# A change to a kernel

A Trainium2 kernel in raw Bass for eight cores. Each change is traced through the code before it is run; then its result is given, and at the end why.

## The inputs

From the reference program:

~~~python
D_MODEL = 1024
BATCH = 8
SEQ = 2048
DEPTH = 1
DEC_BATCH = 128
DEC_SEQ = 8
PAST_LEN = 16384
MIX_WIDTH = D_MODEL
A_WIDTH = MIX_WIDTH // 2
B_WIDTH = MIX_WIDTH - A_WIDTH
H_A = 4
DK_A = A_WIDTH // H_A
DV_A = A_WIDTH // H_A
H_B = 4
DK_B = B_WIDTH // H_B
DV_B = B_WIDTH // H_B
IN_WIDTH = 4 * A_WIDTH + 4 * B_WIDTH
D_FF = 2816
CONV_W = 3
CHUNK = 64
ROPE_BASE = 10000.0
EPS = 1e-6
F32 = jnp.float32
def setup_inputs(seed: int = 0) -> dict:
    key = jax.random.key(seed)
    ks = jax.random.split(key, 20)
    nrm = jax.random.normal
    return {
        "x_prompt": nrm(ks[0], (BATCH, SEQ, D_MODEL), F32),
        "x_sample": nrm(ks[1], (DEC_BATCH, DEC_SEQ, D_MODEL), F32),
        "state_hgrn": 0.3 * nrm(ks[2], (DEPTH, DEC_BATCH, H_A, DK_A, DV_A), F32),
        "state_ret": 0.3 * nrm(ks[3], (DEPTH, DEC_BATCH, H_B, DK_B, DV_B), F32),
        "state_conv": nrm(ks[4], (DEPTH, DEC_BATCH, CONV_W - 1, 2 * D_FF), F32),
        "w_norm1": 1.0 + 0.02 * nrm(ks[5], (DEPTH, D_MODEL), F32),
        "w_in": nrm(ks[6], (DEPTH, D_MODEL, IN_WIDTH), F32) * D_MODEL ** -0.5,
        "hgrn_lb": 0.1 * nrm(ks[7], (DEPTH + 1, A_WIDTH), F32),
        "hgrn_norm_w": 1.0 + 0.02 * nrm(ks[8], (DEPTH, DV_A), F32),
        "ret_norm_w": 1.0 + 0.02 * nrm(ks[9], (DEPTH, DV_B), F32),
        "w_out": nrm(ks[10], (DEPTH, MIX_WIDTH, D_MODEL), F32) * MIX_WIDTH ** -0.5,
        "w_norm2": 1.0 + 0.02 * nrm(ks[11], (DEPTH, D_MODEL), F32),
        "w_ffn_in": nrm(ks[12], (DEPTH, D_MODEL, 2 * D_FF), F32) * D_MODEL ** -0.5,
        "conv_w": nrm(ks[13], (DEPTH, CONV_W, 2 * D_FF), F32) * CONV_W ** -0.5,
        "conv_b": 0.02 * nrm(ks[14], (DEPTH, 2 * D_FF), F32),
        "w_ffn_out": nrm(ks[15], (DEPTH, D_FF, D_MODEL), F32) * D_FF ** -0.5,
        "w_norm_f": 1.0 + 0.02 * nrm(ks[16], (D_MODEL,), F32),
    }
~~~

## The kernel

This version passes the check below. Parts that the changes do not touch are left out, as marked.

~~~python
import contextlib
import numpy as np
import ml_dtypes
import concourse.bass as bass
import concourse.mybir as mybir
from concourse.bass_utils import run_bass_kernel_spmd
F32 = mybir.dt.float32
BF16 = mybir.dt.bfloat16
AF = mybir.ActivationFunctionType
ALU = mybir.AluOpType
AX = mybir.AxisListType
EPS = 1e-6
NT = 17
DFF = 2816
PAST_LEN = 16384
GAM = [1.0 - 2.0 ** (-5 - h) for h in range(4)]
FA, QA, RQ, RK, VA, VB, GA, GB = range(8)
WIN_COLS = [512, 0, 2048, 2560, 1024, 3072, 1536, 3584]
class Mem:
    def __init__(self, nc, base=16640, limit=229312):
        self.nc, self.off, self.limit, self.n = nc, base, limit, 0
    def alloc(self, name, shape, dtype):
        off = (self.off + 31) // 32 * 32
        self.n += 1
        t = self.nc.alloc_sbuf_tensor_at("%s_%d" % (name, self.n), list(shape), dtype, offset=off)
        self.off = off + int(np.prod(shape[1:])) * mybir.dt.size(dtype)
        assert self.off <= self.limit, (name, self.off, self.limit)
        return t
class Own:
    def __init__(self, sem):
        self.sem, self.n = sem, 0
    def mark(self, ins):
        ins.then_inc(self.sem, 1)
        self.n += 1
        return self.n
def build_program():
    nc = bass.Bass("TRN2", target_bir_lowering=False)
    def din(name, shape, dt=F32):
        return nc.dram_tensor(name, list(shape), dt, kind="ExternalInput").ap()
    def dout(name, shape, dt=F32):
        return nc.dram_tensor(name, list(shape), dt, kind="ExternalOutput").ap()
# ... lines 42 to 61 left out
    x1_d = nc.dram_tensor("x1s", [NT, 128, 1024], F32).ap()
    h2_d = nc.dram_tensor("h2s", [16, 128, 1024], BF16).ap()
    mem = Mem(nc)
    x1_off = mem.off + 4096
    X = [mem.alloc("X", [128, 1024], F32) for _ in range(4)]
# ... lines 67 to 74 left out
    E = [mem.alloc("E", [128, 8], F32) for _ in range(2)]
    ES = mem.alloc("ES", [128, 4, 16], F32)
# ... lines 77 to 80 left out
    S = nc.alloc_sbuf_tensor_at("S", [128, 8, 128], F32, offset=s_off)
# ... lines 82 to 167 left out
    PS = nc.alloc_psum_tensor("ps", [128, 4096], F32)
    PSb16 = PS[:].bitcast(BF16)
    def bank(i):
        return PS[:, i * 512:(i + 1) * 512]
    def quarter(i, h):
        return PS[:, i * 512 + h * 128:i * 512 + (h + 1) * 128]
    def bankb(i):
        return PSb16[:, i * 1024:(i + 1) * 1024]
    def eighthb(i, k):
        return PSb16[:, i * 1024 + k * 128:i * 1024 + (k + 1) * 128]
    def heads(ap, n=4):
        return ap.rearrange("p (h d) -> p h d", h=n)
    def over(ap, n):
        return ap.rearrange("p (h o) -> p h o", o=1).broadcast_to([128, n, 128])
    def rows(ap, n):
        return ap.rearrange("p (o d) -> p o d", o=1).broadcast_to([128, n, 128])
# ... lines 184 to 188 left out
    def tile_of(i):
        return 16 if i == 0 else i - 1
    def pos(k):
        return 0 if k == 16 else k + 1
    def par(i):
        return 1 if i == 0 else 0
    def gset(i):
        return 2 if i == 0 else (i - 1) % 2
    def xslot(k):
        return (17 if k == 16 else k + 1) % 4
    UNITS = {i: [i - 1] for i in range(1, 17)}
    STEP = {u: i for i in UNITS for u in UNITS[i]}
    def units(i):
        return UNITS[i] if i in UNITS else []
    def units_thru(i):
        return sum(len(UNITS[j]) for j in UNITS if j <= i)
    def first(i):
        return i if i < 3 else 0
    def t1bank(i):
        return (S0, S1, O1)[i] if i < 3 else S0
    def fbank(i):
        return (A, B, C)[i] if i < 3 else A
    def qbank(i):
        return (D, O0, O1)[i] if i < 3 else D
    def rqbank(i):
        return (A, C, O0)[i] if i < 3 else B
    def vabank(i):
        return (S0, S1)[i] if i < 2 else A
    def vbbank(i):
        return (S0, S1)[i] if i < 2 else B
    def gabank(i):
        return (C, D)[i] if i < 2 else C
    def gbbank(i):
        return (O0, O1)[i] if i < 2 else A
    def kTbank(i):
        return B if i < 2 else D
    def qkbank(i):
        return A if i < 2 else B
    def ogbank(k):
        return O1
    def sample_ft(st_, c):
        n = 22 * (st_ - 1) + c
        return 2 * (n // 3) + n % 3 if n >= 0 and n % 3 < 2 else -1
    def sample_pair(st_, c):
        n = 22 * (st_ - 1) + c
        return n // 3 if n >= 0 and n % 3 == 2 else -1
    DOWN = [[0, 1, 2, 3], [4, 5, 6, 7], [8, 9, 10, 11], [12, 16, 13, 14, 15]]
    DORD = [n for tl in DOWN for n in tl]
    XS2 = (2, 3, 0)
    with contextlib.ExitStack() as stack:
        def sem(name):
            return stack.enter_context(nc.semaphore(name))
        l_small, l_tab, l_convw, l_cbf, l_idf = sem("l_small"), sem("l_tab"), sem("l_convw"), sem("l_cbf"), sem("l_idf")
        l_x = [sem("l_x%d" % i) for i in range(4)]
        l_rope = [sem("l_rope%d" % i) for i in range(3)]
        l_win = [sem("l_win%d" % i) for i in range(8)]
        l_wout, l_wnf = sem("l_wout"), sem("l_wnf")
        l_wfi = [sem("l_wfi%d" % i) for i in range(10)]
        l_wfo = [sem("l_wfo%d" % i) for i in range(3)]
        l_sin, o_sin = [sem("l_sin%d" % i) for i in range(2)], [sem("o_sin%d" % i) for i in range(2)]
        l_sc, o_sc = [sem("l_sc%d" % i) for i in range(2)], [sem("o_sc%d" % i) for i in range(2)]
        o_x1 = [sem("o_x1_%d" % i) for i in range(4)]
        o_h2, l_h2, o_s, o_nc = sem("o_h2"), sem("l_h2"), sem("o_s"), sem("o_nc")
        l_r = [sem("l_r%d" % i) for i in range(3)]
        o_y = [sem("o_y%d" % i) for i in range(3)]
        own_a, own_d, own_p = sem("own_a"), sem("own_d"), sem("own_p")
        p_init, d_cst, a_cst = sem("p_init"), sem("d_cst"), sem("a_cst")
        a_sq, p_rs, a_xn, t_xn, d_hT = sem("a_sq"), sem("p_rs"), sem("a_xn"), sem("t_xn"), sem("d_hT")
        t_f, t_q, t_rk, t_va, t_vb, t_ga, t_gb = (sem("t_f"), sem("t_q"), sem("t_rk"), sem("t_va"), sem("t_vb"),
                                                  sem("t_ga"), sem("t_gb"))
        a_th, a_ff, a_kk, d_qT, d_kT, d_rope, p_rp = (sem("a_th"), sem("a_ff"), sem("a_kk"), sem("d_qT"), sem("d_kT"),
                                                      sem("d_rope"), sem("p_rp"))
        t_kT, t_qk, a_ktok, a_qk = sem("t_kT"), sem("t_qk"), sem("a_ktok"), sem("a_qk")
        a_va, a_vb, a_ga, a_gb = sem("a_va"), sem("a_vb"), sem("a_ga"), sem("a_gb")
        t_rq, t_q32, d_q32 = sem("t_rq"), sem("t_q32"), sem("d_q32")
        t_sc, d_scm = sem("t_sc"), sem("d_scm")
        t_o, t_u, d_S, p_S, p_Sb = sem("t_o"), sem("t_u"), sem("d_S"), sem("p_S"), sem("p_Sb")
        a_osq, d_mv, p_mv, p_nm, a_on, d_og = (sem("a_osq"), sem("d_mv"), sem("p_mv"), sem("p_nm"), sem("a_on"),
                                               sem("d_og"))
        t_og, a_ogT, t_y, d_x1 = sem("t_og"), sem("a_ogT"), sem("t_y"), sem("d_x1")
        a_sq2, p_rs2, a_xn2, t_xn2, d_h2 = sem("a_sq2"), sem("p_rs2"), sem("a_xn2"), sem("t_xn2"), sem("d_h2")
        a_sinb, d_qz, d_vb, t_so, a_so, t_us, d_us, p_sn, a_sn = (
            sem("a_sinb"), sem("d_qz"), sem("d_vb"), sem("t_so"), sem("a_so"), sem("t_us"), sem("d_us"), sem("p_sn"),
            sem("a_sn"))
        t_up, a_cv, a_cy, d_cv, p_cv, a_sgl, p_act = (sem("t_up"), sem("a_cv"), sem("a_cy"), sem("d_cv"), sem("p_cv"),
                                                      sem("a_sgl"), sem("p_act"))
        t_us2, p_ext, a_ext, a_cvs, d_cvs, p_nc, a_sgs, d_acs = (sem("t_us2"), sem("p_ext"), sem("a_ext"), sem("a_cvs"),
                                                                 sem("d_cvs"), sem("p_nc"), sem("a_sgs"), sem("d_acs"))
        t_dn, d_dn, a_ysq, p_yrs, d_y = sem("t_dn"), sem("d_dn"), sem("a_ysq"), sem("p_yrs"), sem("d_y")
        block = stack.enter_context(nc.Block())
        def sync(e):
            def load_x(i):
                e.dma_start(out=X[i % 4][:], in_=x_d[tile_of(i % 17) * 128:tile_of(i % 17) * 128 + 128, :]
                            ).then_inc(l_x[i % 4], 16)
            def load_rope(i):
                e.dma_start(out=rope[i % 3][:].rearrange("p a c -> p (a c)"), in_=rope_d[tile_of(i)]
                            ).then_inc(l_rope[i % 3], 16)
            def load_sin(u):
                if u >= 2:
                    e.wait_ge(o_sin[u % 2], 16 * (u // 2))
                c = 1024 * (u % 2)
                e.dma_start(out=Sin[u % 2][:].rearrange("p j v -> p (j v)"), in_=ss_d[u // 2, :, c:c + 1024]
                            ).then_inc(l_sin[u % 2], 16)
            def store_sin(u):
                c = 1024 * (u % 2)
                if u < 8:
                    e.wait_ge(p_sn, u + 1)
                else:
                    e.wait_ge(a_sn, u - 7)
                e.dma_start(out=nss_d[u // 2, :, c:c + 1024], in_=Sin[u % 2][:].rearrange("p j v -> p (j v)")
                            ).then_inc(o_sin[u % 2], 16)
            n_x1 = [0] * 4
            def store_x1(k):
                e.wait_ge(d_x1, k + 1)
                e.dma_start(out=x1_d[k], in_=X[xslot(k)][:]).then_inc(o_x1[xslot(k)], 16)
                n_x1[xslot(k)] += 1
            def store_h2(k):
                if 4 <= k < 16:
                    e.wait_ge(d_h2, k + 1)
                    e.dma_start(out=h2_d[k], in_=h2st[:].rearrange("p k t -> p (k t)")).then_inc(o_h2, 16)
            load_x(0)
            e.dma_start(out=small[:], in_=small_d).then_inc(l_small, 16)
            e.dma_start(out=cbf[:], in_=cbf_d).then_inc(l_cbf, 16)
            load_x(1)
            load_x(2)
            e.dma_start(out=tab[:], in_=tab_d).then_inc(l_tab, 16)
            for i in range(3):
                load_rope(i)
            load_sin(0)
            load_sin(1)
            e.dma_start(out=idf[:], in_=idf_d).then_inc(l_idf, 16)
            load_x(3)
            e.dma_start(out=convw[:], in_=convw_d).then_inc(l_convw, 16)
            e.wait_ge(d_rope, 1)
            load_rope(3)
            for i in range(2, 17):
                k1 = i - 3
                if k1 >= 0:
                    store_x1(k1)
                for u in units(i - 1):
                    store_sin(u)
                if i + 2 <= 17:
                    if k1 >= 0:
                        e.wait_ge(a_xn2, k1 + 1)
                        e.wait_ge(o_x1[xslot(k1)], 16 * n_x1[xslot(k1)])
                    else:
                        e.wait_ge(a_xn, 1)
                    load_x(i + 2)
                if i + 2 <= 16:
                    e.wait_ge(d_rope, i)
                    load_rope(i + 2)
                for u in units(i - 1):
                    if u + 2 <= 15:
                        load_sin(u + 2)
                if k1 >= 0:
                    store_h2(k1)
            store_x1(14)
            for u in units(16):
                store_sin(u)
            store_h2(14)
            e.wait_ge(p_S, 16)
            for h in range(8):
                e.dma_start(out=nhp_d[h] if h < 4 else nrp_d[h - 4], in_=S[:, h, :]).then_inc(o_s, 16)
            store_x1(15)
            store_h2(15)
            store_x1(16)
            e.wait_ge(o_s, 16 * 8)
            e.dma_start(out=wnf[:], in_=wnf_d).then_inc(l_wnf, 16)
            def load_sc(q):
                if q >= 2:
                    e.wait_ge(o_sc[q % 2], 16 * (q // 2))
                e.dma_start(out=scR[q % 2][:].rearrange("p f r -> p (f r)"), in_=sc_d[:, q * 128:(q + 1) * 128]
                            ).then_inc(l_sc[q % 2], 16)
            def store_sc(q):
                e.wait_ge(p_nc, 4 * (q + 1))
                e.dma_start(out=ncs_d[:, q * 128:(q + 1) * 128], in_=scR[q % 2][:].rearrange("p f r -> p (f r)")
                            ).then_inc(o_sc[q % 2], 16)
            e.wait_ge(a_xn2, 17)
            e.wait_ge(o_x1[1], 16 * 5)
            load_sc(0)
            load_sc(1)
            def load_r(r):
                if r < 3:
                    k = 13 + r
                    e.wait_ge(a_xn2, k + 1)
                    e.wait_ge(o_x1[XS2[r]], 16 * n_x1[XS2[r]])
                else:
                    e.wait_ge(o_y[r % 3], 16 * (r // 3))
                n = DORD[r]
                e.wait_ge(o_x1[xslot(n)], 16 * n_x1[xslot(n)])
                e.dma_start(out=X[XS2[r % 3]][:], in_=x1_d[n]).then_inc(l_r[r % 3], 16)
            for r in range(3):
                load_r(r)
            r = 0
            for s in range(4):
                for q in ((), range(3), range(3, 7), range(7, 11))[s]:
                    store_sc(q)
                    if q + 2 < 11:
                        load_sc(q + 2)
                if s < 3:
                    e.wait_ge(t_up, 44 * (s + 1))
                    e.wait_ge(o_h2, 16 * 12)
                    e.dma_start(out=h2T[:].rearrange("p n k t -> p n (k t)"),
                                in_=h2_d[4 * s + 4:4 * s + 8].rearrange("n p f -> p n f")).then_inc(l_h2, 16)
                if s == 3:
                    e.wait_ge(a_cy, 176)
                    e.dma_start(out=ncp_d, in_=carry[:, 0].rearrange("p f r -> p (f r)")).then_inc(o_nc, 16)
                for n in DOWN[s]:
                    e.wait_ge(d_y, r + 1)
                    e.dma_start(out=y_d[n * 128:(n + 1) * 128, :], in_=X[XS2[r % 3]][:]).then_inc(o_y[r % 3], 16)
                    if r + 3 < NT:
                        load_r(r + 3)
                    r += 1
            for i in range(2):
                e.wait_ge(o_sin[i], 16 * 8)
                e.wait_ge(o_sc[i], 16 * (6 - i))
            for i in range(3):
                e.wait_ge(o_y[i], 16 * ((NT - i + 2) // 3))
            e.wait_ge(o_nc, 16)
        def pool(e):
            own = Own(own_p)
            def load_win(m):
                e.dma_start(out=Win[:, m].rearrange("p k n -> p (k n)"), in_=w_in_d[m], max_dma_last_dim=8192
                            ).then_inc(l_win[m], 16)
            def load_wfi(m):
                e.dma_start(out=Wfi[:, 2 * m:2 * m + 2].rearrange("p c k a f -> p c (k a f)"),
                            in_=w_fi_d[:, 2 * m + 2:2 * m + 4], max_dma_last_dim=8192).then_inc(l_wfi[m + 1], 16)
            def load_wfo(j, ca, cb):
                e.dma_start(out=Wfo[:, ca:cb], in_=w_fo_d[:, ca:cb], max_dma_last_dim=8192).then_inc(l_wfo[j], 16)
            def rs0(i):
                e.wait_ge(a_sq, i + 1)
                k = own.mark(e.tensor_scalar(out=cst[:, 16 + i:17 + i], in0=cst[:, 13 + i:14 + i], scalar1=1.0 / 1024, scalar2=EPS,
                                             op0=ALU.mult, op1=ALU.add))
                e.wait_ge(own_p, k)
                e.tensor_tensor(out=cst[:, 19 + i:20 + i], in0=cst[:, 16 + i:17 + i], in1=mhalf, op=ALU.pow).then_inc(p_rs, 1)
            load_win(FA)
            load_win(QA)
            e.memset(zeros[:], 0.0)
            k = own.mark(e.memset(cst[:, 12:13], -0.5))
            e.wait_ge(own_p, k)
            load_win(RQ)
            load_win(RK)
            rs0(0)
            load_win(VA)
            rs0(1)
            load_win(VB)
            rs0(2)
            load_win(GA)
            load_win(GB)
            e.memset(S[:].rearrange("p h v -> p (h v)"), 0.0)
            for h in range(4):
                e.memset(E[0][:, 4 + h:5 + h], float(GAM[h] ** 128))
                e.memset(E[1][:, 4 + h:5 + h], float(GAM[h] ** 128))
            e.memset(qz[0][:], 0.0)
            e.memset(qz[1][:], 0.0).then_inc(p_init, 1)
            e.dma_start(out=Wout[:].rearrange("p k n -> p (k n)"), in_=w_out_d, max_dma_last_dim=8192).then_inc(l_wout, 16)
            def rsx(i):
                e.wait_ge(a_sq, i + 1)
                k = own.mark(e.tensor_scalar(out=st[:, 1:2], in0=st[:, 0:1], scalar1=1.0 / 1024, scalar2=EPS, op0=ALU.mult,
                                             op1=ALU.add))
                e.wait_ge(own_p, k)
                e.tensor_tensor(out=st[:, 2:3], in0=st[:, 1:2], in1=mhalf, op=ALU.pow).then_inc(p_rs, 1)
            def rs2(k_):
                e.wait_ge(a_sq2, k_ + 1)
                k = own.mark(e.tensor_scalar(out=st[:, 5:6], in0=st[:, 4:5], scalar1=1.0 / 1024, scalar2=EPS, op0=ALU.mult,
                                             op1=ALU.add))
                e.wait_ge(own_p, k)
                e.tensor_tensor(out=st[:, 6:7], in0=st[:, 5:6], in1=mhalf, op=ALU.pow).then_inc(p_rs2, 1)
            def rp(i):
                e.wait_ge(d_rope, i + 1)
                if i >= 1:
                    e.wait_ge(t_qk, i)
                if i >= 2:
                    e.wait_ge(t_u, i - 1)
                e.tensor_tensor(out=qtok[:], in0=rt[0][:, 0:4], in1=rt[1][:, 0:4], op=ALU.add)
                e.tensor_tensor(out=ktok[par(i)][:, 4:8], in0=rt[0][:, 4:8], in1=rt[1][:, 4:8], op=ALU.add).then_inc(p_rp, 1)
            def mvp(k):
                m = mv[k % 2]
                e.wait_ge(d_mv, k + 1)
                e.tensor_tensor(out=m[:, 32:40], in0=m[:, 24:32], in1=mhalf.broadcast_to([128, 8]), op=ALU.pow).then_inc(p_mv, 1)
                e.wait_ge(p_mv, k + 1)
                e.tensor_tensor(out=m[:, 40:44], in0=m[:, 4:8], in1=m[:, 36:40], op=ALU.mult).then_inc(p_nm, 1)
            def Ssc(k):
                e.wait_ge(d_S, k + 1)
                e.tensor_tensor(out=S[:], in0=S[:], in1=over(E[k % 2][:], 8), op=ALU.mult).then_inc(p_S, 1)
                if k < 15:
                    e.wait_ge(p_S, k + 1)
                    e.wait_ge(t_o, k + 1)
                    e.tensor_copy(out=Sb[:], in_=S[:]).then_inc(p_Sb, 1)
            def esc(u):
                h, j = u // 2, 8 * (u % 2)
                if h < 4:
                    e.wait_ge(d_us, u + 1)
                    e.tensor_tensor(out=Sin[u % 2][:], in0=Sin[u % 2][:], in1=over(ES[:, h, j:j + 8], 8), op=ALU.mult
                                    ).then_inc(p_sn, 1)
            rp(0)
            rp(1)
            for i in range(2, 17):
                k, k1 = i - 2, i - 3
                for u in units(i - 1):
                    esc(u)
                if i == 16:
                    e.wait_ge(t_f, 17)
                    load_wfi(FA)
                if i + 1 <= 16:
                    rsx(i + 1)
                if k1 >= 0:
                    rs2(k1)
                Ssc(k)
                if i == 16:
                    e.wait_ge(t_q, 17)
                    load_wfi(QA)
                    load_wfi(RQ)
                    load_wfi(RK)
                rp(i)
                mvp(k)
                if i == 4:
                    e.wait_ge(d_q32, 1)
                    e.dma_start(out=W01[:].rearrange("p c k a f -> p c (k a f)"), in_=w_fi_d[:, 0:2], max_dma_last_dim=8192
                                ).then_inc(l_wfi[0], 16)
                if i == 16:
                    for m, t in ((VA, t_va), (VB, t_vb), (GA, t_ga), (GB, t_gb)):
                        e.wait_ge(t, 17)
                        load_wfi(m)
            def tail(c):
                if c == 2:
                    Ssc(15)
                    rs2(14)
                    mvp(15)
                elif c == 4:
                    mvp(16)
                elif c == 6:
                    rs2(15)
                elif c == 8:
                    e.wait_ge(t_o, 16)
                    e.wait_ge(t_u, 16)
                    load_wfo(0, 0, 6)
                elif c == 9:
                    e.wait_ge(t_y, 34)
                    e.dma_start(out=Wfi[:, 16:20].rearrange("p c k a f -> p c (k a f)"), in_=w_fi_d[:, 18:22],
                                max_dma_last_dim=8192).then_inc(l_wfi[9], 16)
                    e.wait_ge(d_og, 17)
                    load_wfo(1, 6, 13)
                elif c == 10:
                    rs2(16)
                elif c == 13:
                    e.wait_ge(t_xn2, 17)
                    e.wait_ge(o_h2, 16 * 12)
                    load_wfo(2, 13, 22)
            def yrs(r):
                e.wait_ge(a_ysq, r + 1)
                k = own.mark(e.tensor_scalar(out=st[:, 9:10], in0=st[:, 8:9], scalar1=1.0 / 1024, scalar2=EPS, op0=ALU.mult,
                                             op1=ALU.add))
                e.wait_ge(own_p, k)
                if r >= 2:
                    e.wait_ge(d_y, r - 1)
                e.tensor_tensor(out=st[:, 10 + r % 2:11 + r % 2], in0=st[:, 9:10], in1=mhalf, op=ALU.pow).then_inc(p_yrs, 1)
            r = 0
            e.wait_ge(l_convw, 16)
            e.wait_ge(t_us, 32)
            def carried(s):
                w0, w1 = convw[:, 0:44], convw[:, 44:88]
                cold = carry[:, s % 2]
                e.wait_ge(a_cy, 44 * s)
                e.tensor_tensor(out=hl[:], in0=cold, in1=w0.rearrange("p (f o) -> p f o", o=1).broadcast_to([128, 44, 2]), op=ALU.mult)
                k = own.mark(e.tensor_tensor(out=hl1[:], in0=cold[:, :, 1], in1=w1, op=ALU.mult))
                e.wait_ge(own_p, k)
                return own.mark(e.tensor_tensor(out=hl[:, :, 0], in0=hl[:, :, 0], in1=hl1[:], op=ALU.add))
            for s in range(4):
                if s == 0:
                    tail(-1)
                else:
                    kc = carried(s)
                    e.wait_ge(own_p, kc)
                for c in range(22):
                    q = sample_ft(s, c)
                    if q >= 0:
                        ex3 = extS[q % 2][:].rearrange("p (j t) -> p j t", t=10)
                        sc3 = scR[(q // 4) % 2][:, q % 4, :].rearrange("p (j r) -> p j r", r=2)
                        e.wait_ge(l_sc[(q // 4) % 2], 16 * (q // 8 + 1))
                        if q >= 2:
                            e.wait_ge(d_cvs, q - 1)
                        if q == 0:
                            e.wait_ge(o_x1[1], 16 * 5)
                        e.tensor_copy(out=ex3[:, :, 0:2], in_=sc3).then_inc(p_ext, 1)
                    for part in (1, 0):
                        f = 44 * s + 2 * c + (1 - part)
                        gft = part * 22 + c
                        cv = cc[f % 4]
                        if s > 0:
                            e.wait_ge(d_cv, f + 1)
                            e.tensor_tensor(out=cv[:, 0:2], in0=cv[:, 0:2], in1=hl[:, gft, :], op=ALU.add).then_inc(p_cv, 1)
                    j = f // 2
                    e.wait_ge(a_sgl, j + 1)
                    if s > 0:
                        e.wait_ge(p_cv, f - 43)
                    else:
                        e.wait_ge(d_cv, f + 1)
                    if f == 1:
                        e.wait_ge(t_gb, 17)
                        e.wait_ge(t_qk, 17)
                        e.wait_ge(t_us, 32)
                        e.wait_ge(d_kT, 17)
                    if f == 39:
                        e.wait_ge(o_sin[0], 16 * 8)
                        e.wait_ge(o_sin[1], 16 * 8)
                    if c == 0 and s > 0:
                        e.wait_ge(t_dn, 2 * sum(len(DOWN[x]) for x in range(s)))
                    e.tensor_tensor(out=actT[:, c, :], in0=cc[f % 4][:], in1=sgl[j % 2][:], op=ALU.mult).then_inc(p_act, 1)
                    if q >= 0:
                        e.wait_ge(p_ext, q + 1)
                        e.wait_ge(a_ext, q + 1)
                        e.tensor_copy(out=sc3, in_=ex3[:, :, 8:10]).then_inc(p_nc, 1)
                    if s == 0:
                        tail(c)
                for n in DOWN[s]:
                    yrs(r)
                    r += 1
        def tensor(e):
            def T1(i):
                e.wait_ge(a_xn, i + 1)
                if i >= 3:
                    e.wait_ge(d_hT, i)
                    e.wait_ge(d_S, i - 2)
                    e.wait_ge(d_us, units_thru(i - 1))
                for k in range(8):
                    ins = e.transpose(out=eighthb(t1bank(i), k), in_=xn[first(i)][:, k * 128:(k + 1) * 128], identity=identb)
                ins.then_inc(t_xn, 1)
# ... lines 617 to 626 left out
            def Pq(i):
                e.wait_ge(l_win[QA], 16)
                if i >= 3:
                    e.wait_ge(a_ktok, i)
                    e.wait_ge(a_so, units_thru(i - 1) + min(len(units(i)), 1))
                for h in range(4):
                    for k in range(8):
# ... lines 634 to 636 left out
            def rowproj(bk, m, i):
                e.wait_ge(l_win[m], 16)
                for k in range(8):
                    ins = e.matmul(bank(bk), lhsT=hT[i % 3][:, k, :], rhs=Win[:, m, k, :], start=k == 0, stop=k == 7)
                return ins
# ... lines 642 to 661 left out
            def Pva(i):
                if i == 2:
                    e.wait_ge(a_qk, 2)
                elif i > 2:
                    e.wait_ge(a_th, i + 1)
                rowproj(vabank(i), VA, i).then_inc(t_va, 1)
            def Pvb(i):
                if i < 2:
                    e.wait_ge(a_va, i + 1)
                elif i == 2:
                    e.wait_ge(a_ktok, 2)
                else:
                    e.wait_ge(d_rope, i + 1)
                rowproj(vbbank(i), VB, i).then_inc(t_vb, 1)
            def Pga(i):
                if i < 2:
                    e.wait_ge(d_rope, 2)
                elif i == 2:
                    e.wait_ge(a_ga, 1)
                else:
                    e.wait_ge(d_rope, i + 1)
                rowproj(gabank(i), GA, i).then_inc(t_ga, 1)
            def Pgb(i):
                if i < 2:
                    e.wait_ge(d_rope, 3)
                else:
                    e.wait_ge(a_va, i + 1)
                rowproj(gbbank(i), GB, i).then_inc(t_gb, 1)
# ... lines 690 to 710 left out
            def q32T():
                e.wait_ge(l_idf, 16)
                e.wait_ge(d_rope, 2)
                e.wait_ge(a_vb, 2)
                for h in range(4):
                    e.transpose(out=quarter(S0, h), in_=qk32tok[:, 0, h, :], identity=idf[:])
                    ins = e.transpose(out=quarter(S1, h), in_=qk32tok[:, 1, h, :], identity=idf[:])
                ins.then_inc(t_q32, 1)
# ... lines 719 to 771 left out
            def Pog(k):
                e.wait_ge(d_og, k + 1)
                if k == 16:
                    e.wait_ge(d_x1, 16)
                for j in range(8):
                    ins = e.transpose(out=eighthb(ogbank(k), j), in_=og[:, j, :], identity=identb)
                ins.then_inc(t_og, 1)
# ... lines 779 to 790 left out
            def so(u):
# ... lines 792 to 798 left out
                else:
                    e.wait_ge(a_so, u)
                    e.wait_ge(a_ktok, STEP[u])
                if u != units(STEP[u])[0]:
                    e.wait_ge(d_qT, STEP[u] + 1)
                ov = quarter(D, 0)
# ... lines 805 to 849 left out
            for i in range(2, 17):
# ... lines 851 to 853 left out
                Psc(i - 1)
                for u in units(i):
                    so(u)
                if i > 2:
# ... lines 858 to 863 left out
                if i > 2:
                    Pq(i)
                for u in units(i):
                    su(u, i)
                Po(k)
# ... lines 869 to 877 left out
                Pqk(i)
            def tail(c):
                if c == 0:
                    Psc(16)
                    Pog(14)
                elif c == 1:
                    Py(14, 0)
                    Py(14, 1)
                    Pu(15)
                elif c == 2:
                    Po(15)
                elif c == 4:
                    T2(14)
                elif c == 5:
                    Pog(15)
                elif c == 6:
                    Py(15, 0)
                    Py(15, 1)
                elif c == 8:
                    Pog(16)
                elif c == 9:
                    T2(15)
                    Py(16, 0)
                    Py(16, 1)
                elif c == 12:
                    T2(16)
# ... lines 904 to 916 left out
            for s in range(4):
                if s > 0:
                    e.wait_ge(l_h2, 16 * s)
                for c in range(22):
# ... lines 921 to 954 left out
                    if s == 0:
                        tail(c)
                if s == 0:
                    e.wait_ge(d_x1, 17)
# ... lines 959 to 975 left out
        def scalar(e):
            own = Own(own_a)
            def sqx(i):
                e.wait_ge(l_x[i % 4], 16 * (i // 4 + 1))
                if i >= 3:
                    e.wait_ge(t_xn, i)
                e.activation(out=xn[first(i)][:], in_=X[i % 4][:], func=AF.Square,
                             accum_out=cst[:, 13 + i:14 + i] if i < 3 else st[:, 0:1]).then_inc(a_sq, 1)
            def xnx(i):
                e.wait_ge(p_rs, i + 1)
                e.activation(out=xn[first(i)][:], in_=X[i % 4][:], func=AF.Identity,
                             scale=cst[:, 19 + i:20 + i] if i < 3 else st[:, 2:3]).then_inc(a_xn, 1)
            def thx(i):
                e.wait_ge(t_f, i + 1)
                if i >= 3:
                    e.wait_ge(d_kT, i)
                e.activation(out=th[first(i)][:].rearrange("p h t -> p (h t)"), in_=bank(fbank(i)), func=AF.Tanh, scale=0.5).then_inc(a_th, 1)
            def ffx(i):
                e.wait_ge(a_th, i + 1)
                for h in range(4):
                    e.activation(out=(ff[first(i)][:, h, 0:128] if i > 0 else ff8[:, h, :]), in_=th[first(i)][:, h, :], func=AF.Identity, scale=c1[:, h:h + 1], bias=c0[:, h:h + 1]
                                 ).then_inc(a_ff, 1)
            def kkx(i):
                e.wait_ge(a_ff, 4 * i + 4)
                for h in range(4):
                    ins = e.activation(out=th[first(i)][:, h, :], in_=th[first(i)][:, h, :], func=AF.Identity, scale=nc1[:, h:h + 1],
                                       bias=c1[:, h:h + 1])
                ins.then_inc(a_kk, 1)
            def vax(i):
                e.wait_ge(t_va, i + 1)
                if i >= 2:
                    e.wait_ge(t_u, i - 1)
                e.activation(out=vv[par(i)][:, 0:4, :].rearrange("p h d -> p (h d)"), in_=bank(vabank(i)), func=AF.Copy).then_inc(a_va, 1)
# ... lines 1009 to 1017 left out
            def gax(i):
                e.wait_ge(t_ga, i + 1)
                if i >= 3:
                    e.wait_ge(d_og, i - 2)
                e.activation(out=sg[gset(i)][:, 0:4, :].rearrange("p h d -> p (h d)"), in_=bank(gabank(i)), func=AF.Silu).then_inc(a_ga, 1)
            def gbx(i):
                e.wait_ge(t_gb, i + 1)
                e.activation(out=sg[gset(i)][:, 4:8, :].rearrange("p h d -> p (h d)"), in_=bank(gbbank(i)), func=AF.Silu).then_inc(a_gb, 1)
            def ktx(i):
                e.wait_ge(t_kT, i + 1)
                if i >= 2:
                    e.wait_ge(t_u, i - 1)
                e.activation(out=ktok[par(i)][:, 0:4, :].rearrange("p h d -> p (h d)"), in_=bankb(kTbank(i))[:, 0:512], func=AF.Copy
                             ).then_inc(a_ktok, 1)
            def qkx(i):
                e.wait_ge(t_qk, i + 1)
                src = heads(bankb(qkbank(i)), 8)
                if i == 0:
                    e.activation(out=qTS[:, 4:8, :], in_=src[:, 0:4], func=AF.Copy)
                    e.activation(out=kTS[:, 4:8, :], in_=src[:, 4:8], func=AF.Copy).then_inc(a_qk, 1)
                else:
                    if i >= 2:
                        e.wait_ge(t_o, i - 1)
                        e.wait_ge(t_sc, i)
                    e.activation(out=qkT[:, :, 4:8, :], in_=src.rearrange("p (a h) t -> p a h t", a=2), func=AF.Copy).then_inc(a_qk, 1)
            def osq(k):
                if k < 16:
                    e.wait_ge(t_o, k + 1)
                    src = heads(PS[:, O0 * 512:(O1 + 1) * 512], 8)
                else:
                    e.wait_ge(a_so, 16)
                    src = oS[:]
                if k >= 1:
                    e.wait_ge(d_mv, k)
                else:
                    e.wait_ge(d_kT, 3)
                e.activation(out=sq[:], in_=src, func=AF.Square).then_inc(a_osq, 1)
            def onx(k):
                m = mv[k % 2]
                e.wait_ge(p_nm, k + 1)
                if k >= 1:
                    e.wait_ge(t_og, k)
                else:
                    e.wait_ge(d_kT, 3)
                for h in range(8):
                    src = quarter(O0 + h // 4, h % 4) if k < 16 else oS[:, h, :]
                    if h < 4:
                        ins = e.activation(out=og[:, h, :], in_=src, func=AF.Identity, scale=m[:, 32 + h:33 + h])
                    else:
                        ins = e.activation(out=og[:, h, :], in_=src, func=AF.Identity, scale=m[:, 32 + h:33 + h],
                                           bias=m[:, 36 + h:37 + h])
                ins.then_inc(a_on, 1)
            def ogTx(k):
                e.wait_ge(t_og, k + 1)
                if k >= 1:
                    e.wait_ge(t_y, 2 * k)
                src = heads(bankb(ogbank(k)), 8)
                e.activation(out=ogT[:, 0:4, :], in_=src[:, 0:4], func=AF.Identity, scale=nwa)
                e.activation(out=ogT[:, 4:8, :], in_=src[:, 4:8], func=AF.Identity, scale=nwb).then_inc(a_ogT, 1)
            def sq2(k):
                e.wait_ge(d_x1, k + 1)
                if k >= 1:
                    e.wait_ge(t_xn2, k)
                e.activation(out=xn2[:], in_=X[xslot(k)][:], func=AF.Square, accum_out=st[:, 4:5]).then_inc(a_sq2, 1)
            def xn2x(k):
                e.wait_ge(p_rs2, k + 1)
                e.activation(out=xn2[:], in_=X[xslot(k)][:], func=AF.Identity, scale=st[:, 6:7]).then_inc(a_xn2, 1)
            def sox(u):
                r0 = 64 * (u % 2)
                e.wait_ge(t_so, u + 1)
                if u == 0:
                    e.wait_ge(d_kT, 3)
                e.activation(out=oS[r0:r0 + 64, u // 2, :], in_=PS[r0:r0 + 64, D * 512:D * 512 + 128], func=AF.Copy).then_inc(a_so, 1)
            def cast(u):
                e.wait_ge(l_sin[u % 2], 16 * (u // 2 + 1))
                if u >= 1:
                    e.wait_ge(t_so, u)
                e.activation(out=Sinb[:], in_=Sin[u % 2][:], func=AF.Copy).then_inc(a_sinb, 1)
            def rets(u):
                if u >= 8:
                    e.wait_ge(d_us, u + 1)
                    e.activation(out=Sin[u % 2][:], in_=Sin[u % 2][:], func=AF.Copy, scale=float(GAM[u // 2 - 4] ** 8)
                                 ).then_inc(a_sn, 1)
            e.wait_ge(d_cst, 1)
            e.activation(out=cst[:, 28:32], in_=cst[:, 24:28], func=AF.Tanh, scale=0.5).then_inc(a_cst, 1)
            sqx(0)
            sqx(1)
            xnx(0)
            sqx(2)
            xnx(1)
            xnx(2)
            e.wait_ge(d_cst, 4)
            for i in range(3):
                thx(i)
                ffx(i)
                kkx(i)
            vax(0)
            vax(1)
            qkx(0)
            vbx(0)
            vbx(1)
            ktx(0)
            qkx(1)
            gax(0)
            gax(1)
            ktx(1)
            gbx(0)
            gbx(1)
            cast(0)
            sox(0)
            cast(1)
            for i in range(2, 17):
                k, k1 = i - 2, i - 3
                if i > 2:
                    thx(i)
                    ffx(i)
                for u in units(i):
                    sox(u)
                if i > 2:
                    ogTx(k1)
                    kkx(i)
                for u in units(i - 1):
                    rets(u)
                if i + 1 < NT:
                    sqx(i + 1)
                    xnx(i + 1)
                if k1 >= 0:
                    sq2(k1)
                    xn2x(k1)
                osq(k)
                for u in units(i + 1):
                    cast(u)
                vax(i)
                vbx(i)
                gax(i)
                gbx(i)
                ktx(i)
                qkx(i)
                onx(k)
            def tail(c):
                if c == -1:
                    for u in units(16):
                        rets(u)
                elif c == 0:
                    ogTx(14)
                elif c == 2:
                    osq(15)
                    sq2(14)
                elif c == 3:
                    onx(15)
                    xn2x(14)
                    osq(16)
                elif c == 5:
                    ogTx(15)
                    onx(16)
                elif c == 6:
                    sq2(15)
                elif c == 7:
                    xn2x(15)
                elif c == 8:
                    ogTx(16)
                elif c == 10:
                    sq2(16)
                elif c == 11:
                    xn2x(16)
            def silu(f):
                j = f // 2
                if f >= 44:
                    e.wait_ge(p_cv, f - 43)
                else:
                    e.wait_ge(d_cv, f + 1)
                if j >= 2:
                    e.wait_ge(p_act, j - 1)
                e.activation(out=sgl[j % 2][:], in_=cc[f % 4][:], func=AF.Silu).then_inc(a_sgl, 1)
            def silus(q):
                j = q // 2
                e.wait_ge(d_cvs, q + 1)
                if j >= 1:
                    e.wait_ge(d_acs, j)
                e.activation(out=sglS[:], in_=ccS[q % 2][:], func=AF.Silu).then_inc(a_sgs, 1)
            r = 0
            for s in range(4):
                if s == 0:
                    tail(-1)
                    e.wait_ge(t_us, 32)
                    e.wait_ge(t_so, 16)
                    e.wait_ge(l_convw, 16)
                for c in range(22):
                    for part in (1, 0):
                        f = 44 * s + 2 * c + (1 - part)
                        gft = part * 22 + c
                        cv, up = cc[f % 4], bank(f % 4)
                        e.wait_ge(t_up, f + 1)
                        if f >= 4:
                            g = f - 4
                            if g % 2:
                                e.wait_ge(p_act, g // 2 + 1)
                            else:
                                e.wait_ge(a_sgl, g // 2 + 1)
                        e.activation(out=cv[:], in_=up, func=AF.Identity, scale=convw[:, 88 + gft:89 + gft],
                                     bias=convw[:, 132 + gft:133 + gft]).then_inc(a_cv, 1)
                        if s >= 2 and c == 0 and part == 1:
                            e.wait_ge(p_cv, 44 * (s - 1))
                        e.activation(out=carry[:, (s + 1) % 2, gft, :], in_=up[:, 510:512], func=AF.Copy).then_inc(a_cy, 1)
                        if f % 2 == 1:
                            silu(f - 1)
                    q = sample_ft(s, c)
                    if q >= 0:
                        cS, pS = q // 2, 1 - q % 2
                        gft = pS * 22 + cS
                        up = quarter(O1, 0)
                        ex3 = extS[q % 2][:].rearrange("p (j t) -> p j t", t=10)
                        e.wait_ge(t_us2, q + 1)
                        if q == 0:
                            e.wait_ge(o_x1[1], 16 * 5)
                        if q >= 2:
                            e.wait_ge(p_nc, q - 1)
                            e.wait_ge(d_cvs, q - 1)
                            if q % 2:
                                e.wait_ge(d_acs, q // 2)
                            else:
                                e.wait_ge(a_sgs, q // 2)
                        e.activation(out=ex3[:, :, 2:10], in_=up.rearrange("p (j t) -> p j t", t=8), func=AF.Copy).then_inc(a_ext, 1)
                        e.activation(out=ccS[q % 2][:], in_=up, func=AF.Identity, scale=convw[:, 88 + gft:89 + gft],
                                     bias=convw[:, 132 + gft:133 + gft]).then_inc(a_cvs, 1)
                    j = sample_pair(s, c)
                    if j >= 0:
                        silus(2 * j)
                    if s == 0:
                        tail(c)
                for n in DOWN[s]:
                    e.wait_ge(d_dn, 2 * r + 2)
                    if r >= 1:
                        e.wait_ge(p_yrs, r)
                    e.activation(out=xj[:], in_=X[XS2[r % 3]][:], func=AF.Square, accum_out=st[:, 8:9]).then_inc(a_ysq, 1)
                    r += 1
        def vector(e):
            own = Own(own_d)
            def hTx(i):
                e.wait_ge(t_xn, i + 1)
                if i >= 3:
                    e.wait_ge(t_gb, i - 2)
                e.tensor_tensor(out=hT[i % 3][:], in0=heads(bankb(t1bank(i)), 8), in1=wn1b, op=ALU.mult).then_inc(d_hT, 1)
            marks = {}
            def scan(i):
                p_ = Pc[first(i)]
                if i >= 3:
                    e.wait_ge(d_kT, i)
                    e.wait_ge(d_qT, i)
                    e.wait_ge(own_d, marks["E"])
                if i == 0:
                    e.wait_ge(a_ff, 4)
                    f3, p3 = ff8.rearrange("p h (j t) -> p (h j) t", t=8), p_[:].rearrange("p h (j t) -> p (h j) t", t=8)
                    for a, b, d in ((f3, p3, 1), (p3, f3, 2), (f3, p3, 4)):
                        e.tensor_tensor(out=b[:, :, d:8], in0=a[:, :, d:8], in1=a[:, :, 0:8 - d], op=ALU.mult)
                        k = own.mark(e.tensor_copy(out=b[:, :, 0:d], in_=a[:, :, 0:d]))
                        e.wait_ge(own_d, k)
                    marks["P"] = k
                    marks["E"] = own.mark(e.tensor_copy(out=ES[:], in_=p_[:].rearrange("p h (j t) -> p h j t", t=8)[:, :, :, 7]))
                    return
                for h in range(4):
                    e.wait_ge(a_ff, 4 * i + h + 1)
                    ins = e.tensor_tensor_scan(out=p_[:, h, :], data0=ff[first(i)][:, h, 0:128], data1=zeros[:], initial=1.0,
                                               op0=ALU.mult, op1=ALU.add)
                marks["P"] = own.mark(ins)
                e.wait_ge(own_d, marks["P"])
                if i >= 3:
                    e.wait_ge(p_S, i - 2)
                marks["E"] = own.mark(e.tensor_copy(out=E[(i - 1) % 2][:, 0:4], in_=p_[:, :, 127]))
            def recip(i):
                e.wait_ge(own_d, marks["P"])
                if i == 0:
                    marks["R"] = own.mark(e.reciprocal(out=ff8, in_=Pc[0][:]))
                    return
                f_ = ff[first(i)]
                k = own.mark(e.reciprocal(out=f_[:, :, 128:129], in_=Pc[first(i)][:, :, 127:128]))
                e.wait_ge(own_d, k)
                for h in range(4):
                    ins = e.tensor_tensor_scan(out=f_[:, h, 127:0:-1], data0=f_[:, h, 127:0:-1], data1=zeros[:, 0:127],
                                               initial=f_[:, h, 128:129], op0=ALU.mult, op1=ALU.add)
                marks["R"] = own.mark(ins)
            def qTx(i):
                src = heads(bank(qbank(i)))
                e.wait_ge(t_q, i + 1)
# ... lines 1302 to 1340 left out
            def q32():
                e.wait_ge(t_q32, 1)
                e.tensor_copy(out=qk32[:, 0, 4:8], in_=heads(bank(S0)))
                e.tensor_copy(out=qk32[:, 1, 4:8], in_=heads(bank(S1))).then_inc(d_q32, 1)
            def mask(i):
                e.wait_ge(t_sc, i + 1)
                if i >= 2:
                    e.wait_ge(t_o, i - 1)
                e.tensor_tensor(out=scmS[:] if i == 0 else scm[:], in0=heads(PS[:, S0 * 512:(S1 + 1) * 512], 8),
                                in1=rows(maskS if i == 0 else maskP, 8), op=ALU.mult).then_inc(d_scm, 1)
            def Sadd(k):
                e.wait_ge(t_u, k + 1)
                if k >= 1:
                    e.wait_ge(p_Sb, k)
                e.tensor_tensor(out=S[:], in0=heads(PS[:, S0 * 512:(S1 + 1) * 512], 8), in1=S[:], op=ALU.add).then_inc(d_S, 1)
# ... lines 1356 to 1374 left out
            def ogx(k):
                e.wait_ge(a_on, k + 1)
                e.wait_ge(a_gb, pos(k) + 1)
                e.tensor_tensor(out=og[:], in0=og[:], in1=sg[gset(pos(k))][:], op=ALU.mult).then_inc(d_og, 1)
            def x1x(k):
                if k == 16:
                    e.wait_ge(l_x[1], 16 * 5)
                for hf in range(2):
                    Xh = X[xslot(k)][:, hf * 512:(hf + 1) * 512]
                    e.wait_ge(t_y, 2 * k + hf + 1)
                    ins = e.tensor_tensor(out=Xh, in0=bank(O0 + hf), in1=Xh, op=ALU.add)
                ins.then_inc(d_x1, 1)
# ... lines 1387 to 1408 left out
            def vb(u):
                h = u // 2
                if u % 2 == 0:
                    if u >= 2:
                        e.wait_ge(t_us, 2 * u)
                    e.tensor_tensor(out=vblk[:], in0=vv[1][:, h:h + 1, :].broadcast_to([128, 4, 128]), in1=over(vmask, 4),
                                    op=ALU.mult).then_inc(d_vb, 1)
            def uadd(u):
                e.wait_ge(a_sinb, u + 1)
                for gi in range(2):
                    Sf = Sin[u % 2][:, 4 * gi:4 * gi + 4].rearrange("p j v -> p (j v)")
                    e.wait_ge(t_us, 2 * u + gi + 1)
                    ins = e.tensor_tensor(out=Sf, in0=bank(S0 + gi), in1=Sf, op=ALU.add)
                ins.then_inc(d_us, 1)
# ... lines 1423 to 1433 left out
            def keys(i):
                recip(i)
                kTx(i)
# ... lines 1437 to 1450 left out
            for i in range(2, 17):
                k, k1 = i - 2, i - 3
                for u in units(i):
                    vb(u)
                mask(i - 1)
# ... lines 1456 to 1463 left out
                Sadd(k)
                for u in units(i):
                    uadd(u)
                stats(k)
# ... lines 1468 to 1473 left out
                if i > 2:
                    qTx(i)
                for u in units(i + 1):
                    upre(u)
            def tail(c):
                if c == -1:
                    ogx(14)
                elif c == 0:
                    mask(16)
                elif c == 1:
                    x1x(14)
                    Sadd(15)
                elif c == 2:
                    stats(15)
                elif c == 3:
                    stats(16)
                elif c == 4:
                    ogx(15)
                    h2x(14)
                elif c == 6:
                    ogx(16)
                    x1x(15)
                elif c == 9:
                    h2x(15)
                elif c == 10:
                    x1x(16)
                elif c == 12:
                    h2x(16)
            def products(q):
                e.wait_ge(a_sgs, q // 2 + 1)
                e.wait_ge(d_cvs, q + 1)
                e.tensor_tensor(out=actS[:, q // 2, :], in0=ccS[q % 2][:], in1=sglS[:], op=ALU.mult).then_inc(d_acs, 1)
            def yx(r):
                xs = X[XS2[r % 3]]
                if r == 0:
                    e.wait_ge(l_wnf, 16)
                e.wait_ge(p_yrs, r + 1)
                e.scalar_tensor_tensor(out=xs[:], in0=xs[:], scalar=st[:, 10 + r % 2:11 + r % 2], in1=wnf[:], op0=ALU.mult, op1=ALU.mult
                                       ).then_inc(d_y, 1)
            nd = r = 0
            for s in range(4):
                if s == 0:
                    tail(-1)
                for c in range(22):
                    for part in (1, 0):
# ... lines 1519 to 1545 left out
                    if s == 0:
                        tail(c)
                    if c == 1 and s > 0:
                        yx(r)
# ... lines 1550 to 1590 left out
FT_ORDER = [p * 22 + c for c in range(22) for p in (1, 0)]
_CACHE = {}
def kernel(x_prompt, x_sample, state_hgrn, state_ret, state_conv, w_norm1, w_in, hgrn_lb,
# ... lines 1594 to 1632 left out
    R = res.results
# ... lines 1634 to 1646 left out
~~~

## The check

Each version is built for the chip and then run in the instruction-level simulator with its race detector on. The run must end, and the outputs must be finite and agree with the reference within bounds. A version can fail by a data race, a semaphore race, a deadlock, NaN or inf, wrong values, a read of memory that it has not written, or a refusal by the build. The simulator fills memory that was never written with NaN and refuses most reads of bytes that still belong to an earlier tile.

## Change 1, to the kernel above

~~~diff
--- before.py
+++ after.py
@@ -323,10 +323,12 @@
             load_rope(3)
             for i in range(2, 17):
                 k1 = i - 3
+                for u in units(i - 1):
+                    store_sin(u)
+                    if u + 2 <= 15:
+                        load_sin(u + 2)
                 if k1 >= 0:
                     store_x1(k1)
-                for u in units(i - 1):
-                    store_sin(u)
                 if i + 2 <= 17:
                     if k1 >= 0:
                         e.wait_ge(a_xn2, k1 + 1)
@@ -337,9 +339,6 @@
                 if i + 2 <= 16:
                     e.wait_ge(d_rope, i)
                     load_rope(i + 2)
-                for u in units(i - 1):
-                    if u + 2 <= 15:
-                        load_sin(u + 2)
                 if k1 >= 0:
                     store_h2(k1)
             store_x1(14)
@@ -485,8 +484,6 @@
             rp(1)
             for i in range(2, 17):
                 k, k1 = i - 2, i - 3
-                for u in units(i - 1):
-                    esc(u)
                 if i == 16:
                     e.wait_ge(t_f, 17)
                     load_wfi(FA)
@@ -502,6 +499,8 @@
                     load_wfi(RK)
                 rp(i)
                 mvp(k)
+                for u in units(i):
+                    esc(u)
                 if i == 4:
                     e.wait_ge(d_q32, 1)
                     e.dma_start(out=W01[:].rearrange("p c k a f -> p c (k a f)"), in_=w_fi_d[:, 0:2], max_dma_last_dim=8192
@@ -1136,8 +1135,6 @@
                 if i > 2:
                     ogTx(k1)
                     kkx(i)
-                for u in units(i - 1):
-                    rets(u)
                 if i + 1 < NT:
                     sqx(i + 1)
                     xnx(i + 1)
@@ -1145,6 +1142,8 @@
                     sq2(k1)
                     xn2x(k1)
                 osq(k)
+                for u in units(i):
+                    rets(u)
                 for u in units(i + 1):
                     cast(u)
                 vax(i)
@@ -1155,10 +1154,7 @@
                 qkx(i)
                 onx(k)
             def tail(c):
-                if c == -1:
-                    for u in units(16):
-                        rets(u)
-                elif c == 0:
+                if c == 0:
                     ogTx(14)
                 elif c == 2:
                     osq(15)
@@ -1198,7 +1194,6 @@
             r = 0
             for s in range(4):
                 if s == 0:
-                    tail(-1)
                     e.wait_ge(t_us, 32)
                     e.wait_ge(t_so, 16)
                     e.wait_ge(l_convw, 16)
~~~

### Trace

1. The hunks in order:
 - Sync loop: `store_sin(u)` and `load_sin(u + 2)` for `units(i - 1)` move to the top of iteration i, ahead of `store_x1(k1)`. They touch `Sin[u % 2]`, `p_sn`, `a_sn`, `o_sin`, `l_sin`.
 - Sync loop: the later `load_sin` block goes.
 - Pool loop: `esc(u)` over `units(i - 1)` at the top goes.
 - Pool loop: `esc(u)` over `units(i)` appears after `mvp(k)`. It touches `Sin`, `ES`, `d_us`, `p_sn`.
 - Scalar loop: `rets(u)` over `units(i - 1)` goes, and over `units(i)` appears after `osq(k)`. It touches `Sin`, `d_us`, `a_sn`.
 - Scalar tail: `tail(-1)` and its branch go.

2. Sync store and load. `UNITS = {i: [i - 1] for i in range(1, 17)}`, so `units(1)` is [0] and `units(16)` is [15]. At i=2 sync does `store_sin(0)`, then `load_sin(2)`. At i=9 it does `store_sin(7)`, then `load_sin(9)`. At i=16 it does `store_sin(14)`, and `store_sin(15)` follows the loop. Does a load overwrite `Sin` before its store has read it? `load_sin(2)` waits `o_sin[0]` >= 16, which is the full increment of `store_sin(0)`; closed. The Trainium skill's DMA page says only the full 16 means that all the data landed, and each parity has its own semaphore.

3. Does blocking at the top of sync iteration i starve something that feeds `esc`? For i=2, `store_sin(0)` waits `p_sn` >= 1. The Pool's i=2 needs `rsx(3)`, thus `load_x(3)`, issued in the prologue. For a middle i, `rsx(i + 1)` needs `load_x(i + 1)`, issued at sync iteration i-1. `mvp(k)` needs `d_mv` from `stats(k)`, whose lines are partly left out; `osq(k)` is issued before `cast(i)` on scalar. No cycle shows in the printed lines here.

4. Pool `esc`. The Pool calls `rp(0)`, `rp(1)`, then runs `for i in range(2, 17)`.
 Old calls: `units(i - 1)` gives u = 0, 1, ..., 14. The guard `if h < 4` with `h = u // 2` keeps u = 0..7, so 8 increments of `p_sn`.
 New calls: i=2 gives u=1, i=3 gives u=2, i=8 gives u=7, i=9 gives u=8 (h=4, skipped), i=16 gives u=15 (skipped). The kept set is u = 1..7, so 7 increments.
 Is `esc(0)` called anywhere else? The Pool's prologue has no such call, and its `tail` calls only `Ssc`, `rs2`, `mvp` and loads. `p_sn` is incremented only in `esc`, a Pool function printed in full. Unit 0 is never scaled.

5. What does that do to the stores? `store_sin` has `e.wait_ge(p_sn, u + 1)` for u < 8.
 - u=0 waits for 1, now supplied by `esc(1)` at Pool i=2. `Sin[0]` leaves without its decay `ES[:, 0, 0:8]`. It is not a race: `esc(1)` waited `d_us` >= 2, so `uadd(0)` had finished.
 - u=1 waits for 2, supplied by `esc(2)`; both increments are needed, so `esc(1)` is complete.
 - u=6 waits for 7, supplied by `esc(7)` at Pool i=8.
 - u=7 waits for 8, while the total is 7 for the whole program.
 The wait at sync iteration i=9 can never be met.

6. Does the shift itself stall sooner? `store_sin(i - 2)` now needs `esc(i - 1)` at Pool iteration i, behind `rp(i)`, which waits `d_rope` >= i+1. Scalar meanwhile can stand at `cast(i)`, waiting for `load_sin(i)`. The rope and `Prq` lines are left out, so an earlier cycle cannot be settled; either case is the same kind of failure.

7. What follows the wait at i=9? Sync never issues `load_sin(9)`, so `cast(9)`, waiting `l_sin[1]` >= 80, never passes on scalar. `vax(9)` and everything behind it on scalar stop. Sync also never reaches the output stores behind this wait.

8. Scalar `rets`. New calls give u = 1..15, and `if u >= 8` keeps 8..15, so 8 increments of `a_sn`. `store_sin(15)` waits `a_sn` >= 8; the count agrees, and u=15 now falls at i=16, so removing `tail(-1)` loses nothing. Each `rets(u)` waits `d_us` >= u+1, which orders it after `uadd(u)`. `cast(i)` reads the other parity. This part closes.

9. Weighing. Two faults come from one dropped trip: the undecayed state of unit 0 would give wrong values, but outputs are compared only after the run ends. The unmet `p_sn` >= 8 is certain on every schedule and stops the run first. The forecast is a hang, with sync at `store_sin(7)` unless an unseen cycle stops it sooner.

Verdict before the run: it deadlocks (chance of passing: 2 in 100).

### Result

The version deadlocked.

~~~text
DeadlockException: Deadlock detected!
simulate(): machine quiescent with 5 timeline(s) still parked — deadlock:
  Core 0: SP is stuck at I-235 (EventSemaphore, just before kernel.py:298): p_sn (Sem222) is 7 and must be >= 8. Everything found on this core that adds to it has run; PL I-713 (TensorTensor, kernel.py:481) is the last in program order.
  Core 0: PE is stuck at I-4291 (EventSemaphore, just before kernel.py:639): a_va (Sem186) is 9 and must be >= 10. ACT I-9844 (Activation, kernel.py:1007) would add 1, but comes 5 instructions after I-9839, where ACT is stuck; 7 more instructions would add to it.
  Core 0: PL is stuck at I-736 (EventSemaphore, just before kernel.py:446): a_sq (Sem163) is 11 and must be >= 12. ACT I-9893 (Activation, kernel.py:981) would add 1, but comes 54 instructions after I-9839, where ACT is stuck; 5 more instructions would add to it.
  Core 0: ACT is stuck at I-9839 (EventSemaphore, just before kernel.py:1094): l_sin1 (Sem136) is 64 and must be >= 80. SP I-238 (DMACopy, kernel.py:290) would add 16, but comes 3 instructions after I-235, where SP is stuck; 3 more instructions would add to it.
  Core 0: DVE is stuck at I-12403 (EventSemaphore, just before kernel.py:1344): t_sc (Sem193) is 9 and must be >= 10. PE I-4369 (Matmult, kernel.py:737) would add 1, but comes 78 instructions after I-4291, where PE is stuck; 7 more instructions would add to it.
~~~

## Trying a fix

Steps 4 and 5 found it: SP stands at `store_sin(7)` with `p_sn` 7 of 8, because `esc(0)` is never called; ACT's `l_sin1` 64 of 80 follows. A repair has to supply `esc(0)` before `esc(1)`; directly after `rp(1)` is its old place in Pool order.

~~~diff
--- before.py
+++ after.py
@@ -483,4 +483,6 @@
             rp(0)
             rp(1)
+            for u in units(1):
+                esc(u)
             for i in range(2, 17):
                 k, k1 = i - 2, i - 3
~~~

`esc` now runs for units 0 to 7, so `p_sn` reaches 8 and each store waits for its own unit's decay. `esc(0)` waits where it did before the change. The new risk is a cycle past i=9 around `rets`, but the failing run already passed `rets(8)` at scalar i=9 and stopped at the next `cast`, so the early place is workable. `a_sn` still totals 8. A hidden second fault looks unlikely. Chance of passing: 94 in 100.

The patched version passed the check.

The pass confirms that the eighth increment ends the hang and that no cycle lies behind the `rets` move; the patched version was not run on a chip. The outputs now agree within bounds, unit 0's decay included. The patch cures the fault and adds no order beyond what the kernel had. It keeps the moves of the change; `esc(0)` alone stays in its old Pool place, so unit 0's scaling is not issued earlier.

## Why change 1 failed

A wait for at least a count ends only if the program's increments can reach that count. This is arithmetic in the code, and it holds on every schedule. Before the change the Pool loop's first trip, i=2 with `units(i - 1)`, took in unit 0 and supplied the increment. A chip would hang too; the Trainium skill's hang page lists unsatisfiable semaphore waits as a cause.

The trace in hindsight. Steps 4 and 5 decided it and hold, and step 7 named ACT's wait as reported. Step 6 left open an earlier cycle through left-out lines; the failing run shows none before `store_sin(7)`, and the passing run shows none after it. The second fault, unit 0 stored without its decay, follows from the code; the failing run ended before its outputs were compared, and the patched version does not have it.

To carry over. When a call moves from the previous index's units to the current one's, list the indices of the first and last trips under the inner guard, and compare the total of increments with the largest wait on that semaphore.
